# A change to a kernel

A Trainium2 kernel in Tile for eight cores. Each change is traced through the code before it is run; then its result is given, and at the end why.

## The inputs

From the reference program:

~~~python
D_MODEL = 2048
BATCH = 1
SEQ = 256
DEPTH = 2
A_HEADS = 16
A_KV_HEADS = 2
A_HEAD_DIM = 64
WINDOW = 128
B_HEADS = 8
B_HEAD_DIM = 128
CONV_K = 4
DN_CHUNK = 64
C_WIDTH = D_MODEL
C_GROUPS = 8
C_CHUNK = 128
C_GROUP_DIM = C_WIDTH // C_GROUPS
D_FF = -(-8 * D_MODEL // (3 * 256)) * 256
EPS = 1e-6
A_Q = A_HEADS * A_HEAD_DIM
A_KV = A_KV_HEADS * A_HEAD_DIM
B_W = B_HEADS * B_HEAD_DIM
EVEN_IN = A_Q + 2 * A_KV + 4 * B_W + 2 * B_HEADS
MIX_OUT = A_Q + B_W
EVEN_SPLITS = [int(s) for s in np.cumsum([A_Q, A_KV, A_KV, 3 * B_W, B_W, B_HEADS])]
kernel_name = "hybrid_swa_sink_gdn_gmlp_block"
_drawn_inputs = setup_float32
def setup_float32(seed: int = 0) -> dict:
    key = jax.random.key(0)
    ks = jax.random.split(key, 22)
    ne, no = (DEPTH + 1) // 2, DEPTH // 2
    f32 = jnp.float32
    def nrm(k, shape, scale):
        return jax.random.normal(k, shape, f32) * scale
    def gain(k, shape):
        return 1.0 + 0.05 * jax.random.normal(k, shape, f32)
    return {
        "x": nrm(ks[0], (BATCH, SEQ, D_MODEL), 1.0),
        "even_norm": gain(ks[1], (ne, D_MODEL)),
        "even_w_in": nrm(ks[2], (ne, D_MODEL, EVEN_IN), D_MODEL ** -0.5),
        "even_conv": nrm(ks[3], (ne, CONV_K, 3 * B_W), CONV_K ** -0.5),
        "even_a_log": jnp.log(jax.random.uniform(ks[4], (ne, B_HEADS), f32, 1.0, 16.0)),
        "even_dt_bias": nrm(ks[5], (ne, B_HEADS), 0.1),
        "even_sinks": nrm(ks[6], (ne, A_HEADS), 1.0),
        "even_onorm": gain(ks[7], (ne, B_HEAD_DIM)),
        "even_w_out": nrm(ks[8], (ne, MIX_OUT, D_MODEL), MIX_OUT ** -0.5),
        "odd_norm": gain(ks[9], (no, D_MODEL)),
        "odd_w_in": nrm(ks[10], (no, D_MODEL, 2 * C_WIDTH), D_MODEL ** -0.5),
        "odd_ln_g": gain(ks[11], (no, C_WIDTH)),
        "odd_ln_b": nrm(ks[12], (no, C_WIDTH), 0.02),
        "odd_w_s": nrm(ks[13], (no, C_GROUPS, C_CHUNK, C_CHUNK), C_CHUNK ** -0.5),
        "odd_b_s": 1.0 + nrm(ks[14], (no, C_GROUPS, C_CHUNK), 0.1),
        "odd_w_out": nrm(ks[15], (no, C_WIDTH, D_MODEL), C_WIDTH ** -0.5),
        "ffn_norm": gain(ks[16], (DEPTH, D_MODEL)),
        "ffn_w_gate": nrm(ks[17], (DEPTH, D_MODEL, D_FF), D_MODEL ** -0.5),
        "ffn_w_up": nrm(ks[18], (DEPTH, D_MODEL, D_FF), D_MODEL ** -0.5),
        "ffn_w_down": nrm(ks[19], (DEPTH, D_FF, D_MODEL), D_FF ** -0.5),
        "final_norm": gain(ks[20], (D_MODEL,)),
    }
def setup_float32(seed=0):
    import zlib
    import numpy as np
    out = dict(_drawn_inputs(seed))
    spreads = {}
    factors = {'even_dt_bias': 6.187, 'even_sinks': 3.116, 'odd_ln_g': 3.496, 'odd_ln_b': 8.0}
    for name, (base, spread) in spreads.items():
        noise = np.random.default_rng([zlib.crc32(name.encode()), seed]).standard_normal(out[name].shape)
        drawn = base * np.exp(spread * noise) if base else spread * noise
        out[name] = __import__('jax').numpy.asarray(drawn.astype(out[name].dtype))
    for name, factor in factors.items():
        out[name] = (out[name] * factor).astype(out[name].dtype)
    return out
def setup_inputs():
    return {k: jnp.asarray(v).astype(jnp.bfloat16) for k, v in setup_float32(0).items()}
~~~

## The kernel

This version passes the check below. Parts that the changes do not touch are left out, as marked.

~~~python
from contextlib import ExitStack
import ml_dtypes
import numpy as np
import concourse.bass as bass
from concourse import mybir
BF = mybir.dt.bfloat16
F32 = mybir.dt.float32
AF = mybir.ActivationFunctionType
OP = mybir.AluOpType
ALL = ("core_a", "core_b", "hbm")
RG = [list(range(8))]
D = 2048
KT = 16
FF = 704
GW = 2 * FF
EPS = 1e-6
NEG = -1e30
def input_shard_spec():
    return {
        "even_a_log": (None, ALL),
        "even_dt_bias": (None, ALL),
        "even_sinks": (None, ALL),
# ... lines 23 to 41 left out
    m_tstr = np.where(p < f, 0.0, NEG)
    m_lstr = np.where(f < p, 0.0, NEG)
    m_cur = np.where(f <= p, 0.0, NEG)
    s16 = (p // 16 == f // 16) * 1.0
    s32 = (p // 32 == f // 32) * 1.0
    s64 = (p // 64 == f // 64) * 1.0
    tabs = [ident, u, m_tincl, m_lstr, m_tstr, m_cur, s16, s32 - s16, s64 - s32, 1.0 - s64]
    return np.concatenate(tabs, 1).astype(ml_dtypes.bfloat16)
def kernel(tc, ins, outs):
    nc = tc.nc
    out = outs[0]
    out2 = out[0] if len(out.shape) == 3 else out
    x = ins["x"][0]
    d_tab = nc.inline_tensor(_tables(), name="tab")
    mm = nc.tensor.matmul
    V, S, G, T = nc.vector, nc.scalar, nc.gpsimd, nc.tensor
    AXX = mybir.AxisListType.X
    HS = [slice(0, 128), slice(128, 256)]
    with ExitStack() as es:
        cst = es.enter_context(tc.sbuf_pool(name="cst", bufs=1))
        wp = es.enter_context(tc.sbuf_pool(name="wp", bufs=1))
        keep = es.enter_context(tc.sbuf_pool(name="keep", bufs=1))
        tmp = es.enter_context(tc.sbuf_pool(name="tmp", bufs=2))
        nc.scalar.preload_act_table_set("natural_log_exp_and_others")
        rb_att = keep.tile([128, 8, 256], BF, name="rb_att")
        rb_gdn_t = keep.tile([128, 2, 8, 128], BF, name="rb_gdn")
        rb_gdn = [rb_gdn_t[:, h] for h in range(2)]
        rb_h = [keep.tile([128, 8, 2, 128], BF, name=f"rb_h{h}") for h in range(2)]
        rb_ss = [[keep.tile([8, 128], F32, name=f"rb_ss{s}_{h}") for s in range(3)] for h in range(2)]
        rb_rs = [[keep.tile([128, 8, 128], BF, name=f"rb_rs{h}{i}") for i in range(2)] for h in range(2)]
        rb_st = [keep.tile([128, 8, 2], F32, name=f"rb_st{h}") for h in range(2)]
        rb_m = [
            rb_att[:].rearrange("p r (i f) -> p r i f", i=2),
            rb_gdn_t[:].rearrange("p h r f -> p (h r f)").rearrange("p (r i f) -> p r i f", i=2, f=128),
        ]
        rb_f = [[rb_h[h][:].rearrange("p r i f -> p (r i f)").rearrange("p (i r f) -> p i r f", i=2, f=128)[:, i] for i in range(2)] for h in range(2)]
        rb_fs = [keep.tile([128, 8, 3 + h], F32, name=f"rb_fs{h}") for h in range(2)]
        shared = [rb_att[:], rb_gdn_t[:]] + [t[:] for t in rb_st + rb_fs + rb_h]
        shared += [t[:] for h in range(2) for t in rb_ss[h] + rb_rs[h]]
        NSEM = 2 + 2 * (1 + 6 + 3 + 2 + 2 + 1 + 2 + 2 + 1) + 2
        cc = es.enter_context(tc.collective(replica_groups=RG, shared_outs=shared, sems=NSEM))
        sem_it = iter(cc.sems)
        def send(dst, src, repeat=None, rearrange=None):
            s = next(sem_it)
            inc = cc.remote_dma_broadcast_einops(dst, src, remote_sem=s, repeat=repeat, rearrange=rearrange)
            cc.wait_inc(s, inc, acquire=[dst])
        hist, hold = [], []
        def wdma(depth, out, in_):
            i = nc.sync.dma_start(out=out, in_=in_)
            if hold:
                tc.add_manual_dep(
                    i.ins,
                    hold.pop().ins.name,
                    mybir.DependencyInfo(mybir.DependencyClass.Sync, mybir.DependencyReason.DATA),
                    reason="exchange first",
                )
            if len(hist) >= depth:
                tc.add_manual_dep(
                    i.ins,
                    hist[-depth].ins.name,
                    mybir.DependencyInfo(mybir.DependencyClass.Sync, mybir.DependencyReason.DATA),
                    reason="bounded queue",
                )
            hist.append(i)
        st1 = es.enter_context(ExitStack())
        act = st1.enter_context(tc.sbuf_pool(name="act", bufs=1))
        psA = st1.enter_context(tc.psum_pool(name="psA", bufs=2))
        psS = st1.enter_context(tc.psum_pool(name="psS", bufs=5))
        psO = st1.enter_context(tc.psum_pool(name="psO", bufs=1))
        O0 = 4096 * 6 + 2112 + 512
        O1 = O0 + 8192
        O2 = O1 + 5632 * 8
        xn = [wp.tile([128, D], BF, name=f"xn{h}", offset=O2 + 4096 * h) for h in range(2)]
        xT = wp.tile([128, KT, 256], BF, name="xT", offset=O2 + 12288)
        junk = wp.tile([128, D], BF, name="junk", offset=O2 + 8192)
        tab = cst.tile([128, 10, 128], BF, name="tab")
        nc.sync.dma_start(out=xn[0][:], in_=x[0:128, :])
        vecs = cst.tile([48, 128], BF, name="vecs")
        V.memset(vecs[:], 0.0)
        vecs2 = cst.tile([8, 128], BF, name="vecs2")
        ones_b = cst.tile([128, 256], BF, name="ones_b")
        G.memset(ones_b[:], 1.0)
        ident = cst.tile([128, 128], BF, name="ident")
        G.affine_select(out=ident[:], in_=ones_b[:, 0:128], compare_op=OP.is_equal, fill=0.0, base=0, pattern=[[-1, 128]], channel_multiplier=1)
        ones_f = cst.tile([128, 128], F32, name="ones_f")
        V.memset(ones_f[:], 1.0)
        tabf = cst.tile([128, 2, 128], F32, name="tabf")
        G.affine_select(out=tabf[:, 0, :], in_=ones_f[:], compare_op=OP.is_equal, fill=0.0, base=0, pattern=[[-1, 128]], channel_multiplier=1)
        G.affine_select(out=tabf[:, 1, :], in_=ones_f[:], compare_op=OP.is_ge, fill=0.0, base=0, pattern=[[1, 128]], channel_multiplier=-1)
        identf, uf = tabf[:, 0, :], tabf[:, 1, :]
        nc.scalar.dma_start(out=vecs[0:16, :], in_=ins["even_norm"][0].rearrange("(r n) -> r n", n=128))
        gp_small = cst.tile([128, 8], F32, name="gp_small")
        pid = nc.sync.partition_id()
        pid_g = nc.gpsimd.partition_id()
        nc.sync.dma_start(out=xn[1][:], in_=x[128:256, :])
        pid_a = nc.scalar.partition_id()
        conv = ins["even_conv"][0]
        for g in (1, 2, 0):
            nc.scalar.dma_start(out=vecs[28 + 4 * g : 32 + 4 * g, :], in_=conv[:, bass.ds(pid_a * 128 + 1024 * g, 128)])
        nc.gpsimd.dma_start(gp_small[:, 0:1], ins["even_a_log"][0].partition_broadcast(128))
        nc.gpsimd.dma_start(gp_small[:, 1:2], ins["even_dt_bias"][0].partition_broadcast(128))
        nc.gpsimd.dma_start(gp_small[:, 2:4], ins["even_sinks"][0].partition_broadcast(128))
        nc.gpsimd.dma_start(vecs[26:27, :], ins["even_onorm"][:, :])
        xres_n = [act.tile([128, 256], BF, name=f"xresn{h}") for h in range(2)]
        for h in range(2):
            nc.gpsimd.dma_start(xres_n[h][:], x[128 * h : 128 * h + 128, bass.ds(pid_g * 256, 256)])
        win = ins["even_w_in"][0].rearrange("(j p) c -> p j c", p=128)
        grp = {}
        for i, n in ((0, "k"), (1, "v"), (2, "q"), (3, "qa"), (5, "z")):
            grp[n] = wp.tile([128, KT, 128], BF, name=f"w_{n}", offset=4096 * i)
        w_ka = wp.tile([128, KT, 64], BF, name="w_ka", offset=4096 * 4)
        w_vb = wp.tile([128, KT, 64], BF, name="w_vb", offset=4096 * 6)
        w_ab2 = cst.tile([128, KT, 2], BF, name="w_ab2")
        w_ab = wp.tile([128, KT, 16], BF, name="w_ab", offset=4096 * 6 + 2112)
        def ld_grp(n, off):
            for a in range(2):
                wdma(3, grp[n][:, 8 * a : 8 * a + 8, :], win[:, 8 * a : 8 * a + 8, bass.ds(off, 128)])
        wdma(3, w_ab[:], win[:, :, 5376:5392])
        ld_grp("k", pid * 128 + 2304)
        wdma(3, w_vb[:], win[:, :, bass.ds((pid // 4) * 64 + 1152, 64)])
        for n, r, ap in [
            ("ffn_norm", 16, ins["ffn_norm"][0].rearrange("(r n) -> r n", n=128)),
            ("odd_norm", 18, ins["odd_norm"][0].rearrange("(r n) -> r n", n=128)),
            ("ffn_norm", 20, ins["ffn_norm"][1].rearrange("(r n) -> r n", n=128)),
            ("odd_ln_g", 22, ins["odd_ln_g"][0].rearrange("(r n) -> r n", n=128)),
        ]:
            nc.sync.dma_start(vecs2[r - 16 : r - 14, :], ap)
        wdma(3, tab[:], d_tab[:, :].rearrange("p (a b) -> p a b", b=128))
        ld_grp("q", pid * 128 + 1280)
        ld_grp("v", pid * 128 + 3328)
        wdma(3, w_ka[:], win[:, :, bass.ds((pid // 4) * 64 + 1024, 64)])
        ld_grp("qa", pid * 128)
        ld_grp("z", pid * 128 + 4352)
        lnb = cst.tile([2, 256], BF, name="lnb")
        V.memset(lnb[:], 1.0)
        nc.sync.dma_start(lnb[0:1, :], ins["odd_ln_b"][:, :])
        wsn = cst.tile([128, 128], BF, name="wsn")
        nc.sync.dma_start(wsn[:], ins["odd_w_s"][0, 0])
        bsrow = cst.tile([2, 128], BF, name="bsrow")
        nc.sync.dma_start(bsrow[1:2, :], ins["odd_b_s"][0])
        gfin_f = cst.tile([128, 256], F32, name="gfin_f")
        gfin = cst.tile([128, 256], BF, name="gfin")
# ... lines 184 to 187 left out
        w_o0 = wp.tile([128, KT, 256], BF, name="w_o0", offset=O0)
        def gu_tile(off, n):
            return wp.tile([128, 2, GW], BF, name=n, offset=off)
        gu0 = [gu_tile(O1 + 5632 * i, f"gua_{i}") for i in range(8)]
        w_oi = [wp.tile([128, KT, 256], BF, name=f"w_oi{i}", offset=8192 * i) for i in range(2)]
        w_oo = wp.tile([128, KT, 256], BF, name="w_oo", offset=16384)
        def ld_gu(L, gu, depth, sub=range(8)):
            src = [ins[n][L].rearrange("(t k p) c -> t p k c", p=128, k=2) for n in ("ffn_w_gate", "ffn_w_up")]
            for i in sub:
                depth = min(depth, 2 if L == 0 and i > 4 else 3)
                wdma(depth, gu[i][:, :, 0:FF], src[0][i])
                nc.sync.dma_start(out=gu[i][:, :, FF : FF + 64], in_=src[1][i][:, :, 640:FF])
                wdma(depth, gu[i][:, :, FF + 64 : GW], src[1][i][:, :, 0:640])
        def ld_dn(L):
            for i in range(6):
                n = 128 if i < 5 else 64
                for a in range(2):
                    c = slice(1024 * a, 1024 * a + 1024)
                    wdma(4, dn[i][0:n, c], ins["ffn_w_down"][L, 128 * i : 128 * i + n, c])
        def ld_256(t, src, depth, off=None):
            r = src.rearrange("(j p) c -> p j c", p=128)
            for a in range(4):
                s = slice(4 * a, 4 * a + 4)
                wdma(depth, t[:, s, :], r[:, s, :] if off is None else r[:, s, bass.ds(off, 256)])
        ld_256(w_o0, ins["even_w_out"][0], 3)
        ld_gu(0, gu0, 3)
        epsc = cst.tile([128, 1], F32, name="epsc")
        V.memset(epsc[:], EPS)
        zeps = cst.tile([128, 2], F32, name="zeps")
        V.memset(zeps[:, 0:1], 0.0)
        V.memset(zeps[:, 1:2], EPS)
        nhalf = cst.tile([128, 1], F32, name="nhalf")
        V.memset(nhalf[:], -0.5)
        ones8 = cst.tile([8, 128], F32, name="ones8")
# ... lines 222 to 224 left out
        def keep_warm(n):
            p = psS.tile([128, 256], F32, name="ps_s")
            for _ in range(n):
                mm(p[:], ones_b[:, 0:128], ones_b[:], start=True, stop=True)
        warm = psA.tile([128, 256], F32, name="ps_a")
        for i in range(11):
            mm(warm[:], ones_b[:, 0:128], ones_b[:], start=True, stop=True)
        pv = psS.tile([128, 16], BF, name="ps_s")
        T.transpose(pv[:], vecs[0:16, :], ident[0:16, 0:16])
        g_even = cst.tile([128, 16], F32, name="g_even")
        V.tensor_copy(g_even[:], pv[:])
        xps = {}
        for n in ("k", "q", "v"):
            xps[n] = act.tile([128, 259], BF, name=f"xp_{n}")
            if n == "k":
                ka = act.tile([128, 2, 256], BF, name="ka")
# ... lines 241 to 243 left out
        ssx = act.tile([128, 2], F32, name="ssx")
        rx = act.tile([128, 2], F32, name="rx")
        rxd = act.tile([128, 2, 128], F32, name="rxd")
        rx_bc = act.tile([128, 256], F32, name="rx_bc")
        for h in range(2):
            S.activation(junk[:], xn[h][:], AF.Square, accum_out=ssx[:, h : h + 1])
        def x_group(h, b):
            p = psS.tile([128, 4, 128], BF, name="ps_s")
            for i in range(4):
                j = 4 * b + i
                T.transpose(p[:, i, :], xn[h][:, 128 * j : 128 * j + 128], ident[:])
            if h == 0 or b < 3:
                V.tensor_tensor(xT[:, 4 * b : 4 * b + 4, HS[h]], p[:], g_even[:, 4 * b : 4 * b + 4].unsqueeze(2).to_broadcast([128, 4, 128]), op=OP.mult)
            else:
                for i in range(4):
                    j = 4 * b + i
                    S.activation(xT[:, j, HS[h]], p[:, i, :], AF.Copy, scale=g_even[:, j : j + 1])
        G.tensor_copy(w_ab2[:, :, 0:1], w_ab[:, :, bass.ds(pid_g, 1)])
        G.tensor_copy(w_ab2[:, :, 1:2], w_ab[:, :, bass.ds(pid_g + 8, 1)])
        pin = {"k": psA.tile([128, 256], F32, name="ps_a")}
        def inproj_k(h):
            for k in range(KT):
                if h == 0 and k == 8:
                    keep_warm(5)
                mm(pin["k"][:, HS[h]], grp["k"][:, k, :], xT[:, k, HS[h]], start=(k == 0), stop=(k == KT - 1))
# ... lines 269 to 275 left out
        ea = act.tile([128, 1], F32, name="ea")
# ... lines 277 to 281 left out
        ab = act.tile([128, 2, 2], F32, name="ab")
        pab = psS.tile([128, 2, 2], F32, name="ps_s")
        def ab_mm(h):
            for k in range(KT):
                mm(pab[:, h, :], xT[:, k, HS[h]], w_ab2[:, k, :], start=(k == 0), stop=(k == KT - 1))
            V.tensor_scalar(ab[:, 0, h : h + 1], pab[:, h, 1:2], rx[:, h : h + 1], gp_small[:, 1:2], op0=OP.mult, op1=OP.add)
            V.tensor_scalar_mul(ab[:, 1, h : h + 1], pab[:, h, 0:1], rx[:, h : h + 1])
        ab_mm(0)
        inproj_k(0)
        pr = psS.tile([128, 2, 128], F32, name="ps_s")
# ... lines 292 to 294 left out
        pv2 = psS.tile([128, 48], BF, name="ps_s")
        T.transpose(pv2[:], vecs[:, :], ident[0:48, 0:48])
        gv = cst.tile([128, 48], F32, name="gv")
        V.tensor_copy(gv[:], pv2[:])
        g_on = gv[:, 26:27]
        diag = act.tile([128, 12, 128], BF, name="diag")
        def mk_diag(g, eng=V):
            for i in range(4 * g, 4 * g + 4):
                eng.tensor_scalar_mul(diag[:, i, :], ident[:], gv[:, 28 + i : 29 + i])
# ... lines 304 to 306 left out
        def inproj(n, parts=(0, 1, 2, 3)):
            if n not in pin:
                pin[n] = psA.tile([128, 256], F32, name="ps_a")
            for a in parts:
                for k in range(4 * a, 4 * a + 4):
                    mm(pin[n][:], grp[n][:, k, :], xT[:, k, :], start=(k == 0), stop=(k == KT - 1))
            return pin[n]
        def sig(o, c, step):
            if step == 0:
                S.activation(o[:], c[:], AF.Exp, scale=-1.0)
            elif step == 1:
                S.activation(o[:], o[:], AF.Ln, bias=1.0)
            else:
                S.activation(o[:], o[:], AF.Exp, scale=-1.0)
        cs, pcs, sgs = {}, {}, {}
        def conv_x(n):
            xp = xps[n]
            V.tensor_tensor(xp[:, 3:259], pin[n][:], rx_bc[:], op=OP.mult)
        def conv_mm(n, gi):
            pc = psS.tile([128, 256], F32, name="ps_s")
            for i in range(4):
                mm(pc[:], diag[:, 4 * gi + i, :], xps[n][:, i : i + 256], start=(i == 0), stop=(i == 3))
            c = tmp.tile([128, 256], F32, name="sgc", tag="t1k", bufs=6)
            V.tensor_single_scalar(c[:], pc[:], -40.0, op=OP.max)
            pcs[n], sgs[n] = c, tmp.tile([128, 256], F32, name="sgo", tag="t1k", bufs=6)
        def conv_sig(n, step):
            sig(sgs[n], pcs[n], step)
        def conv_out(n):
            o = act.tile([128, 256], BF, name=f"cs_{n}")
            V.tensor_tensor(o[:], pcs[n][:], sgs[n][:], op=OP.mult)
            cs[n] = o
        def l2n(n, scale):
            o = cs[n]
            sq = tmp.tile([128, 256], BF, name="l2sq", tag="th", bufs=8)
            V.tensor_tensor(sq[:], o[:], o[:], op=OP.mult)
            p = psS.tile([128, 256], F32, name="ps_s")
            mm(p[:], ones_b[:, 0:128], sq[:], start=True, stop=True)
            r = tmp.tile([128, 256], F32, name="l2r", tag="t1k", bufs=6)
            S.activation(r[:], p[:], AF.Ln, bias=epsc[:, 0:1])
            S.activation(r[:], r[:], AF.Exp, scale=-0.5)
            return r
        def l2n_out(n, r, scale):
            on = act.tile([128, 256], BF, name=n + "T")
            V.scalar_tensor_tensor(on[:], cs[n][:], scale, r[:], op0=OP.mult, op1=OP.mult)
            return on
        a_raw, b_raw = ab[:, 0, :], ab[:, 1, :]
        le = act.tile([128, 2, 2], F32, name="le")
# ... lines 354 to 357 left out
        sp = act.tile([128, 2], F32, name="sp")
        V.scalar_tensor_tensor(sp[:], a_raw, 0.0, le[:, 0, :], op0=OP.max, op1=OP.add)
        lbeta = act.tile([128, 2], F32, name="lbeta")
        V.scalar_tensor_tensor(lbeta[:], b_raw, 0.0, le[:, 1, :], op0=OP.min, op1=OP.subtract)
        gpos = act.tile([128, 2], F32, name="gpos")
        V.tensor_scalar(gpos[:], sp[:], ea[:, 0:1], -1.0, op0=OP.mult, op1=OP.mult)
        beta = act.tile([128, 2], F32, name="beta")
        S.activation(beta[:], lbeta[:], AF.Exp)
        hT = keep.tile([128, 2, 256], F32, name="hT")
# ... lines 367 to 369 left out
        va = [act.tile([128, 64], BF, name=f"va{h}") for h in range(2)]
        def va_mm(h):
            p = psS.tile([128, 64], F32, name="ps_s")
            for k in range(KT):
                mm(p[:], xT[:, k, HS[h]], w_vb[:, k, :], start=(k == 0), stop=(k == KT - 1))
            return p
        def inproj_ka(parts):
            if "ka" not in pin:
                pin["ka"] = psA.tile([64, 256], F32, name="ps_a")
            for a in parts:
                for k in range(4 * a, 4 * a + 4):
                    mm(pin["ka"][:], w_ka[:, k, :], xT[:, k, :], start=(k == 0), stop=(k == KT - 1))
        pg = psS.tile([128, 2], F32, name="ps_s")
        mm(pg[:], uf, gpos[:], start=True, stop=True)
        ngam = act.tile([128, 2], F32, name="ngam")
        V.tensor_scalar_mul(ngam[:], pg[:], -1.0)
        gamlb = act.tile([128, 2], F32, name="gamlb")
        V.tensor_tensor(gamlb[:], pg[:], lbeta[:], op=OP.add)
        dec, pgl, decD, exs = [], [], [], []
        def pgl_mm(h):
            pp_ = psS.tile([128, 2, 128], F32, name="ps_s")
            mm(pp_[:, 0, :], gpos[:, h : h + 1].to_broadcast([128, 128]), uf, start=True, stop=True)
            mm(pp_[:, 1, :], gpos[:, h : h + 1].to_broadcast([128, 128]), uf, start=True, stop=False)
            mm(pp_[:, 1, :], lbeta[:, h : h + 1].to_broadcast([128, 128]), identf, start=False, stop=True)
            pgl.append(pp_)
        def decay(h):
            ex = act.tile([128, 3, 128], F32, name=f"ex{h}")
            V.scalar_tensor_tensor(ex[:, 0, :], pgl[h][:, 0, :], -1.0, m_lstr, op0=OP.mult, op1=OP.add)
            V.scalar_tensor_tensor(ex[:, 1, :], pgl[h][:, 1, :], ngam[:, h : h + 1], m_tstr, op0=OP.add, op1=OP.add)
            V.scalar_tensor_tensor(ex[:, 2, :], pgl[h][:, 0, :], ngam[:, h : h + 1], m_tincl, op0=OP.add, op1=OP.add)
            exs.append(ex)
        def decay_exp(h):
            ex = exs[h]
            d = act.tile([128, 3, 128], BF, name=f"dec{h}")
            S.activation(d[:, 0, :], ex[:, 0, :], AF.Exp, bias=gamlb[:, h : h + 1])
            S.activation(d[:, 1:3, :], ex[:, 1:3, :], AF.Exp)
            dec.append(d)
        def decay_d(h):
            dD = act.tile([128, 2, 128], BF, name=f"decD{h}")
            V.tensor_tensor(dD[:], dec[h][:, 0:2, :], b16.unsqueeze(1).to_broadcast([128, 2, 128]), op=OP.mult)
            decD.append(dD)
# ... lines 411 to 429 left out
        glast = act.tile([128, 1], F32, name="glast")
        V.tensor_copy(glast[:], pgl[0][:, 0, 127:128])
        kd0 = act.tile([128, 1], F32, name="kd0")
        S.activation(kd0[:], ngam[:, 0:1], AF.Exp, bias=glast[:, 0:1])
        eb = act.tile([128, 2, 128], BF, name="eb")
        S.activation(eb[:], pgl[1][:], AF.Exp)
        AA, DD, XX, LT = [], [], [], []
        for h in range(2):
            p = psS.tile([128, 128], F32, name="ps_s")
            mm(p[:], kT[:, HS[h]], kT[:, HS[h]], start=True, stop=True)
            dd = tmp.tile([128, 2, 128], BF, name="iD", bufs=4)
            V.tensor_tensor(dd[:], p[:].unsqueeze(1).to_broadcast([128, 2, 128]), decD[h][:], op=OP.mult)
            xx = tmp.tile([128, 2, 128], BF, name="iX", bufs=4)
# ... lines 443 to 445 left out
        for h in range(2):
            p = AA[h]
            a = act.tile([128, 128], BF, name=f"A{h}")
            V.tensor_tensor(a[:], p[:], dec[h][:, 1, :], op=OP.mult)
            AA[h] = a
        for h in range(2):
            l = []
            for i, m in enumerate((b32, b64, b128)):
                lt = act.tile([128, 128], BF, name=f"LT{h}{i}")
# ... lines 455 to 459 left out
        pk = psS.tile([128, 128], BF, name="ps_s")
        T.transpose(pk[:], kT[:, 0:128], ident[:])
        kd = act.tile([128, 128], BF, name="kd")
        S.activation(kd[:], pk[:], AF.Copy, scale=kd0[:, 0:1])
        kbg = act.tile([128, 128], BF, name="kbg")
        G.tensor_tensor(kbg[:], kT[:, 128:256], eb[:, 1, :], op=OP.mult)
        wsm = cst.tile([128, 128], BF, name="wsm")
        G.affine_select(out=wsm[:], in_=wsn[:], compare_op=OP.is_ge, fill=0.0, base=0, pattern=[[-1, 128]], channel_multiplier=1)
        dn = [wp.tile([128, D], BF, name=f"dn_{i}", offset=O2 + 4096 * i) for i in range(6)]
        G.memset(dn[5][64:128, :], 0.0)
        att = act.tile([128, 256], BF, name="att")
        sinks = gp_small[:, 2:4]
        nsink = act.tile([128, 2], F32, name="nsink")
        V.tensor_scalar_mul(nsink[:], sinks, -1.0)
        sA = [dict() for _ in range(2)]
        def att_s(h):
            nk = 128 * (h + 1)
            ps = psS.tile([128, 2, 256], F32, name="ps_s")
            mask = tab[:, 5 - h : 6, :].rearrange("p a b -> p (a b)")
            for hd in range(2):
                mm(ps[:, hd, 0:nk], qa[:, HS[h]], ka[:, hd, 0:nk], start=True, stop=False)
                mm(ps[:, hd, 0:nk], ident[:], mask, start=False, stop=True)
            sA[h] = dict(ps=ps, nk=nk)
        def att_a(h):
            ps, nk = sA[h]["ps"], sA[h]["nk"]
            mx = act.tile([128, 8], F32, name=f"mx{h}")
            pr_ = act.tile([128, 2, 256], F32, name=f"prb{h}")
            V.reduce_max(mx[:, 0:2], ps[:, :, 0:nk], axis=AXX)
            V.scalar_tensor_tensor(mx[:, 2:4], mx[:, 0:2], -1.0, nsink[:], op0=OP.mult, op1=OP.min)
            V.tensor_tensor(mx[:, 4:6], sinks, mx[:, 2:4], op=OP.add)
            for hd in range(2):
                S.activation(pr_[:, hd, 0:nk], ps[:, hd, 0:nk], AF.Exp, bias=mx[:, 2 + hd : 3 + hd], accum_out=mx[:, 6 + hd : 7 + hd])
            S.activation(mx[:, 4:6], mx[:, 4:6], AF.Exp)
            sA[h].update(mx=mx, pr=pr_)
        def att_b(h):
            mx, pr_, nk = sA[h]["mx"], sA[h]["pr"], sA[h]["nk"]
            V.tensor_tensor(mx[:, 4:6], mx[:, 4:6], mx[:, 6:8], op=OP.add)
            V.reciprocal(mx[:, 4:6], mx[:, 4:6])
            pb = act.tile([128, 2, 256], BF, name=f"pb{h}")
            for hd in range(2):
                V.tensor_scalar_mul(pb[:, hd, 0:nk], pr_[:, hd, 0:nk], mx[:, 4 + hd : 5 + hd])
            sA[h]["pb"] = pb
        def att_c(h):
            pb = sA[h]["pb"]
            pT = psS.tile([128, 2, 2, 128], BF, name="ps_s")
# ... lines 505 to 507 left out
            pTs = act.tile([128, 2, 2, 128], BF, name=f"pTs{h}")
# ... lines 509 to 514 left out
        def att_d(h):
            pTs = sA[h]["pTs"]
            pav = psS.tile([128, 128], F32, name="ps_s")
            for hd in range(2):
                for b in range(h + 1):
                    mm(pav[64 * hd : 64 * hd + 64, :], va[b][:], pTs[:, hd, b, :], start=(b == 0), stop=(b == h))
            V.tensor_copy(att[:, HS[h]], pav[:])
        def neumann(step):
            pd = [None, None]
            for h in range(2):
                pd[h] = psS.tile([128, 2, 128], F32, name="ps_s")
# ... lines 526 to 529 left out
                d1 = tmp.tile([128, 2, 128], BF, name="iD", bufs=4)
# ... lines 531 to 534 left out
        def neumann_x(step):
            for h in range(2):
                px = psS.tile([128, 2, 128], F32, name="ps_s")
                x0, d1 = XX[h], DD[h]
                mm(px[:, 0, :], x0[:, 1, :], d1[:, 0, :], start=True, stop=True)
                mm(px[:, 1, :], d1[:, 0, :], x0[:, 1, :], start=True, stop=True)
                x1 = tmp.tile([128, 2, 128], BF, name="iX", bufs=4)
                V.tensor_tensor(x1[:], px[:], x0[:], op=OP.add)
                XX[h] = x1
        lx = [None, None]
        def merge_a(step):
            for h in range(2):
                p = psS.tile([128, 128], F32, name="ps_s")
                mm(p[:], LT[h][step][:], XX[h][:, 0, :], start=True, stop=True)
                lx[h] = tmp.tile([128, 128], BF, name="iLX", bufs=4)
                S.copy(lx[h][:], p[:])
        def merge_b(step):
            for h in range(2):
                x0 = XX[h]
                p = psS.tile([128, 2, 128], F32, name="ps_s")
                mm(p[:, 1, :], lx[h][:], x0[:, 1, :], start=True, stop=True)
                if step < 2:
                    mm(p[:, 0, :], x0[:, 1, :], lx[h][:], start=True, stop=True)
                x1 = tmp.tile([128, 2, 128], BF, name="iX", bufs=4)
                sl = slice(0, 2) if step < 2 else slice(1, 2)
                V.tensor_tensor(x1[:, sl, :], x0[:, sl, :], p[:, sl, :], op=OP.subtract)
                XX[h] = x1
# ... lines 562 to 594 left out
        pvv = psS.tile([128, 2, 128], BF, name="ps_s")
        for h in range(2):
            T.transpose(pvv[:, h, :], cs["v"][:, HS[h]], ident[:])
        vb = act.tile([128, 2, 128], BF, name="vb")
# ... lines 599 to 604 left out
        phT = psS.tile([128, 2, 2, 128], BF, name="ps_s")
# ... lines 606 to 608 left out
        pws = psS.tile([128, 8], BF, name="ps_s")
        T.transpose(pws[:], vecs2[:, :], ident[0:8, 0:8])
        gv2 = cst.tile([128, 8], F32, name="gv2")
# ... lines 612 to 614 left out
        hg0 = keep.tile([128, 2, 256], F32, name="hg0")
        def pre_gain0(h):
            for i in range(2):
                G.tensor_scalar_mul(hg0[:, i, HS[h]], hT[:, i, HS[h]], g_ffn[0][:, i : i + 1])
        XT = [XX[h][:, 1, :] for h in range(2)]
        p = psS.tile([128, 128], F32, name="ps_s")
        mm(p[:], XT[0], vb[:, 0, :], start=True, stop=True)
        uA = act.tile([128, 128], BF, name="uA")
# ... lines 623 to 625 left out
        qa = act.tile([128, 256], BF, name="qa")
        pS = psS.tile([128, 128], F32, name="ps_s")
        mm(pS[:], kd[:], uA[:], start=True, stop=True)
        S1 = act.tile([128, 128], BF, name="S1")
# ... lines 630 to 637 left out
        p = psS.tile([128, 128], F32, name="ps_s")
        mm(p[:], kbg[:], S1[:], start=True, stop=True)
        rB = act.tile([128, 128], BF, name="rB")
        V.tensor_tensor(rB[:], vb[:, 1, :], p[:], op=OP.subtract)
        QK = []
        for h in range(2):
            p = psS.tile([128, 128], F32, name="ps_s")
            mm(p[:], kT[:, HS[h]], qT[:, HS[h]], start=True, stop=True)
            a = act.tile([128, 128], BF, name=f"QK{h}")
            V.tensor_tensor(a[:], p[:], dec[h][:, 2, :], op=OP.mult)
            QK.append(a)
        att_s(0)
        inproj("z", (1,))
        p = psS.tile([128, 128], F32, name="ps_s")
        mm(p[:], XT[1], rB[:], start=True, stop=True)
        uB = act.tile([128, 128], BF, name="uB")
        V.tensor_copy(uB[:], p[:])
        qd = act.tile([128, 128], BF, name="qd")
        V.tensor_tensor(qd[:], qT[:, 128:256], eb[:, 0, :], op=OP.mult)
        inproj("z", (2,))
        pot = psO.tile([128, 2, 128], F32, name="po")
        mm(pot[:, 0, :], uA[:], QK[0][:], start=True, stop=True)
        mm(pot[:, 1, :], S1[:], qd[:], start=True, stop=False)
        mm(pot[:, 1, :], uB[:], QK[1][:], start=False, stop=True)
        inproj("z", (3,))
        gsq = tmp.tile([128, 2, 128], BF, name="gsq", tag="th", bufs=8)
        S.activation(gsq[:], pot[:], AF.Square)
        att_a(0)
        zc = tmp.tile([128, 256], F32, name="sgc", tag="t1k", bufs=6)
        zo = tmp.tile([128, 256], F32, name="sgo", tag="t1k", bufs=6)
        zs = act.tile([128, 256], F32, name="zs")
        V.tensor_tensor(zs[:], pin["z"][:], rx_bc[:], op=OP.mult)
        V.tensor_single_scalar(zc[:], zs[:], -40.0, op=OP.max)
        att_s(1)
        pn = psS.tile([128, 256], F32, name="ps_s")
        mm(pn[:], ones_b[:, 0:128], gsq[:].rearrange("p a b -> p (a b)"), start=True, stop=True)
        gr = tmp.tile([128, 256], F32, name="gr", tag="t1k", bufs=6)
        S.activation(gr[:], pn[:], AF.Ln, scale=1.0 / 128, bias=epsc[:, 0:1])
        att_b(0)
        sig(zo, zc, 0)
        sig(zo, zc, 1)
        att_c(0)
        sig(zo, zc, 2)
        S.activation(gr[:], gr[:], AF.Exp, scale=-0.5)
        att_a(1)
        keep_warm(1)
        att_d(0)
        send(rb_att[:, :, HS[0]], att[:, HS[0]], repeat="R p f -> S p R f")
        go = act.tile([128, 256], F32, name="go")
        V.scalar_tensor_tensor(go[:], pot[:].rearrange("p a b -> p (a b)"), g_on, zs[:], op0=OP.mult, op1=OP.mult)
        V.tensor_tensor(go[:], go[:], gr[:], op=OP.mult)
        keep_warm(4)
        att_b(1)
        att_c(1)
        for h in range(2):
            gs = act.tile([128, 128], BF, name=f"gs{h}")
            last = V.tensor_tensor(gs[:], go[:, HS[h]], zo[:, HS[h]], op=OP.mult)
            send(rb_gdn[h], gs[:], repeat="R p f -> S p R f")
        keep_warm(2)
        att_d(1)
        send(rb_att[:, :, HS[1]], att[:, HS[1]], repeat="R p f -> S p R f")
        keep_warm(9)
        def pre_gain(h, gain):
            for i in range(2):
                S.activation(hg0[:, i, HS[h]], hT[:, i, HS[h]], AF.Copy, scale=gain[:, i : i + 1])
        nc.scalar.preload_act_table_set("gelu_and_others")
        ms.__exit__(None, None, None)
        hold.append(last)
        ld_dn(0)
        st1.close()
        psA = es.enter_context(tc.psum_pool(name="psB", bufs=5))
        psS = es.enter_context(tc.psum_pool(name="psT", bufs=3))
        wq = es.enter_context(tc.sbuf_pool(name="wq", bufs=1))
        a_t = [wq.tile([128, 6, 128], BF, name=f"a_{h}") for h in range(2)]
        for h in range(2):
            G.memset(a_t[h][64:128, 5, :], 0.0)
        rs_t = [wq.tile([128, 2, 8, 128], BF, name=f"rs_{h}") for h in range(2)]
        gu1 = [gu_tile(O0, "gub_0")]
        gu1 += [wq.tile([128, 2, GW], BF, name=f"gub_{i}") for i in range(1, 5)]
        gu1 += [gu_tile(O1 + 5632 * i, f"gub_{i}") for i in range(5, 8)]
        ld_256(w_oi[0], ins["odd_w_in"][0], 4, pid * 256 + 2048)
        ld_256(w_oi[1], ins["odd_w_in"][0], 4, pid * 256)
        ld_256(w_oo, ins["odd_w_out"][0], 4)
        ld_gu(1, gu1, 3)
        sqt = {}
        def publish(h, i, gain, src):
            sb = tmp.tile([128, 128], BF, name="hg", tag="tq", bufs=6)
            V.scalar_tensor_tensor(sb[:], src, gain[:, i : i + 1], hg0[:, i, HS[h]], op0=OP.mult, op1=OP.add)
            send(rb_h[h][:, :, i, :], sb[:], repeat="R p f -> S p R f")
            V.tensor_tensor(hT[:, i, HS[h]], hT[:, i, HS[h]], src, op=OP.add)
            if i == 0:
                sqt[h] = tmp.tile([128, 2, 128], BF, name="hsq", tag="th", bufs=8)
            S.activation(sqt[h][:, i, :], hT[:, i, HS[h]], AF.Square)
        def publish_ss(h, stage, next_gain):
            p = psS.tile([128, 128], F32, name="ps_s")
            for i in range(2):
                mm(p[:], ones_b[:, 0:128], sqt[h][:, i, :], start=(i == 0), stop=(i == 1))
            sr = tmp.tile([1, 128], F32, name="hsr", tag="th", bufs=8)
            S.copy(sr[:], p[0:1, :])
            send(rb_ss[h][stage][:], sr[:], repeat="R p f -> S (R p) f")
            if next_gain is not None:
                pre_gain(h, next_gain)
        def rstd_col(h, stage):
            p = psS.tile([128, 1], F32, name="ps_s")
            mm(p[:], rb_ss[h][stage][:], ones8[:, 0:1], start=True, stop=True)
            c = tmp.tile([128, 1], F32, name="rcol")
            V.tensor_single_scalar(c[:], p[:], EPS, op=OP.add)
            G.tensor_tensor(c[:], c[:], nhalf[:], op=OP.pow)
            return c
        def rstd_dg(c):
            dg = tmp.tile([128, 128], F32, name="rdg", tag="th", bufs=8)
            V.tensor_scalar_mul(dg[:], identf, c[:, 0:1])
            return dg
        def rstd_bc(dg):
            p = psS.tile([128, 128], F32, name="ps_s")
            mm(p[:], ones_f[:], dg[:], start=True, stop=True)
            r = tmp.tile([128, 128], F32, name="rbc", tag="th", bufs=8)
            S.copy(r[:], p[:])
            return r
        KO = [2 * r + i for i in range(2) for r in range(8)]
        def w_out(h, ms_=(0, 1)):
            for m in ms_:
                p = psA.tile([128, 128], F32, name="ps_a")
                for k in [*range(8, KT), *range(8)]:
                    rhs = rb_att[:, k, HS[h]] if k < 8 else rb_gdn[h][:, k - 8, :]
                    mm(p[:], w_o0[:, k, 128 * m : 128 * m + 128], rhs, start=(k == 8), stop=(k == 7))
                publish(h, m, g_ffn[0], p[:])
        QL = [
            [(0, 0), (0, 128), (1, 0), (1, 128)],
            [(0, 256), (0, 384), (1, 256), (1, 384)],
            [(0, 512), (0, 640), (1, 512)],
        ]
        def gu_w(gu, k, g, c):
            t = gu[k // 2]
            c += g * (FF + 64)
            return t[:, k % 2, c : c + 128]
        rr = {}
        def gu_mm(h, gu, q, pgu, idx, ks=range(KT)):
            rb = rb_h[h][:].rearrange("p r i f -> p (r i) f")
            for i in idx:
                g, c = QL[q][i]
                for n in ks:
                    k = KO[n]
                    mm(pgu[:, i, :], gu_w(gu, k, g, c), rb[:, k, :], start=(n == 0), stop=(n == KT - 1))
        def gu_start(q):
            return psA.tile([128, 4, 128], F32, name="ps_a")
        def gu_epi(h, q, pgu, mid=None):
            a = a_t[h]
            r = rr[h]
            n = len(QL[q])
            sc = tmp.tile([128, 4, 128], F32, name="ffs", tag="t2k", bufs=3)
            V.tensor_tensor(sc[:, 0:n], pgu[:, 0:n], r[:].unsqueeze(1).to_broadcast([128, n, 128]), op=OP.mult)
            sg = tmp.tile([128, 2, 128], F32, name="ffg", tag="t1k", bufs=6)
# ... lines 791 to 793 left out
            if q == 2:
                us = tmp.tile([64, 128], F32, name="ffu", tag="th", bufs=8)
# ... lines 796 to 802 left out
        def gu_q0(h, gu, ss=None):
            pgu = gu_start(0)
            gu_mm(h, gu, 0, pgu, (0,))
            if ss is not None:
                ss()
            gu_mm(h, gu, 0, pgu, (1, 2, 3))
            return pgu
        def gu_q1(h, gu, stage, p0, mid=None):
            pgu = gu_start(1)
            dg = rstd_dg(rstd_col(h, stage))
            gu_mm(h, gu, 1, pgu, (0, 1))
            if mid is not None:
                mid()
            rr[h] = rstd_bc(dg)
            gu_epi(h, 0, p0)
            gu_mm(h, gu, 1, pgu, (2, 3))
            return pgu
        def gu_q(h, gu, q):
            pgu = gu_start(q)
            gu_mm(h, gu, q, pgu, range(len(QL[q])))
            return pgu
        dnp = {}
        def dn_mm(h, i, q, ks, last):
            a = a_t[h]
            if ks[0] == 0:
                dnp[i, q] = psA.tile([128, 4, 128], F32, name="ps_a")
# ... lines 829 to 838 left out
        def dn_cp(h, i, q, later=False):
            dst = rs_t[h][:, i, 4 * q : 4 * q + 4, :]
            if q == 0:
                V.tensor_copy(dst, dnp[i, q][:])
            else:
                S.copy(dst, dnp[i, q][:])
                if i == 1 or not later:
                    dn_send(h, i)
        def dn_send(h, i):
            send(rb_rs[h][i][:], rs_t[h][:, i], rearrange="R p S f -> S p R f")
        def dn_i0(h, last=False, early=False):
            for q in range(2):
                dn_mm(h, 0, q, (0, 1, 2, 3), last)
            if early:
                dn_mm(h, 1, 0, (0, 1, 2, 3), last)
            for q in range(2):
                dn_mm(h, 0, q, (4, 5), last)
                dn_cp(h, 0, q, early)
        def dn_i1(h, q, last=False, early=False):
            dn_mm(h, 1, q, (4, 5) if early else (0, 1, 2, 3, 4, 5), last)
            dn_cp(h, 1, q)
        def tree(h, i, dst):
            r = rb_rs[h][i]
            t4 = tmp.tile([128, 4, 128], BF, name="rt4", tag="t1k", bufs=6)
            V.tensor_tensor(t4[:], r[:, 0:4], r[:, 4:8], op=OP.add)
            t2_ = tmp.tile([128, 2, 128], BF, name="rt2", tag="th", bufs=8)
            V.tensor_tensor(t2_[:], t4[:, 0:2], t4[:, 2:4], op=OP.add)
            V.tensor_tensor(dst, t2_[:, 0], t2_[:, 1], op=OP.add)
        wsT = cst.tile([128, 128], BF, name="wsT")
        cpl = cst.tile([128, 2, 128], F32, name="cpl")
        G.tensor_scalar_mul(gfin_f[:], gfin[:], float(np.sqrt(D)))
        def odd_w(step):
            if step == 0:
                p = psS.tile([128, 128], BF, name="ps_s")
                T.transpose(p[:], wsm[:], ident[:])
                V.tensor_copy(wsT[:], p[:])
            elif step == 1:
                p = psS.tile([1, 128], F32, name="ps_s")
                mm(p[:], ones_b[:, 0:1], wsT[:], start=True, stop=True)
                V.tensor_copy(bsrow[0:1, :], p[:])
            else:
                p = psS.tile([128, 2, 128], F32, name="ps_s")
# ... lines 881 to 883 left out
        def odd_v(h, epi):
            rb = rb_h[h][:].rearrange("p r i f -> p (r i) f")
            pv_ = psA.tile([128, 256], F32, name="ps_a")
# ... lines 887 to 892 left out
            v = wq.tile([128, 256], F32, name=f"v{h}")
            sts = tmp.tile([128, 2], F32, name="sts")
            S.activation(v[:], pv_[:], AF.Gelu, scale=rn[:, 0:1], accum_out=sts[:, 0:1])
            jk = tmp.tile([128, 256], BF, name="jk", tag="th", bufs=8)
# ... lines 897 to 899 left out
        def odd_ln(h, v):
            sm = tmp.tile([128, 2], F32, name="sm2")
            V.tensor_reduce(out=sm[:], in_=rb_st[h][:].rearrange("p r f -> p f r"), axis=AXX, op=OP.add)
            mu = tmp.tile([128, 4], F32, name="mu")
            V.scalar_tensor_tensor(mu[:, 0:2], sm[:], 1.0 / D, zeps[:], op0=OP.mult, op1=OP.add)
            V.scalar_tensor_tensor(mu[:, 2:3], mu[:, 0:1], mu[:, 0:1], mu[:, 1:2], op0=OP.mult, op1=OP.subtract)
            V.tensor_scalar(mu[:, 3:4], mu[:, 2:3], -1.0, EPS, op0=OP.mult, op1=OP.max)
            G.tensor_tensor(mu[:, 3:4], mu[:, 3:4], nhalf[:], op=OP.pow)
            return mu
        def odd_vh(v, mu):
            vh = tmp.tile([128, 256], BF, name="vh", tag="th", bufs=8)
            V.tensor_scalar(vh[:], v[:], mu[:, 0:1], mu[:, 3:4], op0=OP.subtract, op1=OP.mult)
            return vh
        def odd_u(h, rn):
            rb = rb_h[h][:].rearrange("p r i f -> p (r i) f")
            us_ = []
            for m in range(2):
                pu = psA.tile([128, 128], F32, name="ps_a")
# ... lines 918 to 921 left out
                u = tmp.tile([128, 128], F32, name="ou", tag="ou", bufs=4)
# ... lines 923 to 926 left out
        def odd_mix(h, us_, vh):
            pm = psS.tile([128, 2, 128], F32, name="ps_s")
            for m in range(2):
                mm(pm[:, m, :], vh[:, 128 * m : 128 * m + 128], wsT[:], start=True, stop=True)
            for m in range(2):
                mx_ = tmp.tile([128, 128], F32, name="mxd", tag="th", bufs=8)
                mo = tmp.tile([128, 128], BF, name="mo", tag="tq", bufs=6)
                V.scalar_tensor_tensor(mx_[:], pm[:, m, :], g_ln[:, m : m + 1], cpl[:, m, :], op0=OP.mult, op1=OP.add)
                V.tensor_tensor(mo[:], mx_[:], us_[m][:], op=OP.mult)
                send(rb_m[h][:, :, m, :], mo[:], repeat="R p f -> S p R f")
        def odd_out(h):
            rb = rb_m[h].rearrange("p r i f -> p (r i) f")
            for m in range(2):
                p = psA.tile([128, 128], F32, name="ps_a")
                for n, k in enumerate(KO):
                    mm(p[:], w_oo[:, k, 128 * m : 128 * m + 128], rb[:, k, :], start=(n == 0), stop=(n == KT - 1))
                publish(h, m, g_ffn[1], p[:])
        def token_major(h):
            p = psS.tile([128, 2, 128], F32, name="ps_s")
            for i in range(2):
                T.transpose(p[:, i, :], hT[:, i, HS[h]], identf)
            t = wq.tile([128, 2, 128], F32, name=f"hn{h}")
            S.copy(t[:], p[:])
            return t
        fs_t = {}
        def last_pre(h, hn):
            p = []
            for c, n in ((0, 128), (128, 64), (192, 64)):
                t = psS.tile([128, n], F32, name="ps_s")
                mm(t[:], identf, hn[:].rearrange("p i f -> p (i f)")[:, c : c + n], start=True, stop=False)
                p.append(t)
            return p
        def last_tail(h, i, src, c, n, dst, last):
            if h not in fs_t:
                fs_t[h] = tmp.tile([128, 3 + h], F32, name=f"fs{h}")
                V.memset(fs_t[h][:, 2 + h : 3 + h], D * EPS / 8)
            hf = tmp.tile([128, 128], BF, name="hf", tag="th", bufs=8)
            V.tensor_tensor(hf[:, 0:n], src, gfin_f[:, c : c + n], op=OP.mult)
            send(dst, hf[:, 0:n], repeat="R p f -> S p R f")
            jk = tmp.tile([128, 128], BF, name="jk", tag="th", bufs=8)
            S.activation(jk[:, 0:n], src, AF.Square, accum_out=fs_t[h][:, i : i + 1])
            if last:
                send(rb_fs[h][:], fs_t[h][:], repeat="R p f -> S p R f")
        def last_sum(h, hn, i):
            t1 = tmp.tile([128, 128], F32, name="rt1", tag="th", bufs=8)
            tree(h, i, t1[:])
            V.tensor_tensor(hn[:, i, :], hn[:, i, :], t1[:], op=OP.add)
            last_tail(h, i, hn[:, i, :], 128 * i, 128, rb_f[h][i], i == 1)
# ... lines 975 to 977 left out
        def dn_piece(j):
            for e in range(2):
                p = psA.tile([128, 4, 64], F32, name="ps_a")
                for k in range(6):
                    w = dn[k][:].rearrange("p (r s f) -> p s r f", s=4, f=64)[:, 2 + j, 4 * e : 4 * e + 4]
                    mm(p[:], a_t[1][:, k, :], w, start=(k == 0), stop=(k == 5))
                if e == 0:
                    V.tensor_copy(rs_p[:, j, 0:4], p[:])
                else:
                    S.copy(rs_p[:, j, 4:8], p[:])
            send(rb_p[:, j], rs_p[:, j], rearrange="R p S f -> S p R f")
        def last_acc(i, acc):
            if i == 0:
                src, r, c, n, dst = acc[0][:], rb_rs[1][0], 0, 128, rb_f[1][0]
            else:
                src, r, c, n, dst = acc[i][:], rb_p[:, i - 1], 64 + 64 * i, 64, rf_p[:, i - 1]
            for k in range(8):
                mm(src, ident[:], r[:, k, :], start=False, stop=(k == 7))
            last_tail(1, i, src, c, n, dst, i == 2)
        def last_rstd(h):
            s1 = tmp.tile([128, 1], F32, name="s1")
            V.tensor_reduce(out=s1[:], in_=rb_fs[h][:].rearrange("p r f -> p (r f)"), axis=AXX, op=OP.add)
            G.tensor_tensor(s1[:], s1[:], nhalf[:], op=OP.pow)
            return s1
        def last_out(h, s1):
            of = rs_t[h][:].rearrange("p i r f -> p (i r f)").rearrange("p (r i f) -> p r i f", i=2, f=128)
            def scale(eng, lo, hi):
                parts = [(of[:, lo:hi, 0, :], rb_f[h][0][:, lo:hi])]
                if h == 0:
                    parts.append((of[:, lo:hi, 1, :], rb_f[h][1][:, lo:hi]))
                else:
                    parts.append((of[:, lo:hi, 1, :].rearrange("p r (j f) -> p j r f", j=2), rf_p[:, :, lo:hi]))
                for d, r in parts:
                    if eng is V:
                        V.tensor_scalar_mul(d, r, s1[:, 0:1])
                    else:
                        S.activation(d, r, AF.Copy, scale=s1[:, 0:1])
            def store(q, lo, hi):
                q.dma_start(out=out2[128 * h : 128 * h + 128, 256 * lo : 256 * hi], in_=of[:, lo:hi].rearrange("p r i f -> p (r i f)"))
# ... lines 1017 to 1023 left out
        def odd_begin(h):
            t1 = tmp.tile([128, 2, 128], F32, name="rt1", tag="t1k", bufs=6)
            for i in range(2):
                tree(h, i, t1[:, i, :])
                publish(h, i, g_odd, t1[:, i, :])
        def odd_stage(h, gu, stage, ho):
# ... lines 1030 to 1039 left out
            gu_epi(ho, 2, pgu2)
            dn_i0(ho, gu is gu1, True)
        with tc.manual_schedule(engines={mybir.EngineType.PE, mybir.EngineType.Pool, mybir.EngineType.DVE, mybir.EngineType.Activation}):
            pq = {}
# ... lines 1044 to 1064 left out
            hn0 = token_major(0)
            pq[0] = gu_q0(0, gu1)
            odd_stage(1, gu1, 2, 0)
            odd_out(1)
            dn_send(0, 0)
# ... lines 1070 to 1072 left out
            hn1 = token_major(1)
            pq[1] = gu_q0(1, gu1)
            for i in range(2):
                last_sum(0, hn0, i)
            gu_epi(1, 1, gu_q1(1, gu1, 2, pq[1]))
            p2 = gu_q(1, gu1, 2)
            s1 = last_rstd(0)
            gu_epi(1, 2, p2)
# ... lines 1081 to 1089 left out
~~~

## The check

Each version is built for the chip and then run in the instruction-level simulator with its race detector on. The run must end, and the outputs must be finite and agree with the reference within bounds. A version can fail by a data race, a semaphore race, a deadlock, NaN or inf, wrong values, a read of memory that it has not written, or a refusal by the build. The simulator fills memory that was never written with NaN and refuses most reads of bytes that still belong to an earlier tile. Tile gives a tile its slot at its first write; tiles of one tag take their slots in the order in which the code first writes them, while other ready work may be reordered; a deadlock over slots is found when the kernel is built.

## Change 1, to the kernel above

~~~diff
--- before.py
+++ after.py
@@ -109,7 +109,7 @@
         psS = st1.enter_context(tc.psum_pool(name="psS", bufs=5))
         psO = st1.enter_context(tc.psum_pool(name="psO", bufs=1))
         O0 = 4096 * 6 + 2112 + 512
-        O1 = O0 + 8192
+        O1 = O0 + 8640
         O2 = O1 + 5632 * 8
         xn = [wp.tile([128, D], BF, name=f"xn{h}", offset=O2 + 4096 * h) for h in range(2)]
         xT = wp.tile([128, KT, 256], BF, name="xT", offset=O2 + 12288)
@@ -712,9 +712,9 @@
         for h in range(2):
             G.memset(a_t[h][64:128, 5, :], 0.0)
         rs_t = [wq.tile([128, 2, 8, 128], BF, name=f"rs_{h}") for h in range(2)]
-        gu1 = [gu_tile(O0, "gub_0")]
-        gu1 += [wq.tile([128, 2, GW], BF, name=f"gub_{i}") for i in range(1, 5)]
-        gu1 += [gu_tile(O1 + 5632 * i, f"gub_{i}") for i in range(5, 8)]
+        gu1 = [gu_tile(24576 + 5632 * i, f"gub_{i}") for i in range(2)]
+        gu1 += [wq.tile([128, 2, GW], BF, name=f"gub_{i}") for i in range(2, 7)]
+        gu1 += [gu_tile(O1 + 5632 * i, f"gub_{i}") for i in range(7, 8)]
         ld_256(w_oi[0], ins["odd_w_in"][0], 4, pid * 256 + 2048)
         ld_256(w_oi[1], ins["odd_w_in"][0], 4, pid * 256)
         ld_256(w_oo, ins["odd_w_out"][0], 4)
~~~

### Trace

1. Hunks.
 - Hunk 1: `O1 = O0 + 8640` instead of `O0 + 8192`. It moves `gu0`, `O2`, `xn`, `xT`, `junk`, `dn` and the last `gub` tile, all in pool `wp`.
 - Hunk 2: `gub_0` and `gub_1` go to `wp` offsets 24576 and 30208; `gub_2` to `gub_6` are allocated from `wq`; only `gub_7` stays at `O1 + 5632 * 7`. No PSUM bank or semaphore changes, and the list still has 2 + 5 + 1 = 8 tiles in index order.

2. Offsets. O0 = 24576 + 2112 + 512 = 27200. O1 was 35392 and is now 35840. O2 = O1 + 45056, formerly 80448, now 80896. One `gu_tile` is 2 × 1408 × 2 = 5632 bytes. `w_o0` takes 27200–35392, so it ends 448 bytes below O1 and meets no `gu0` tile. `xT` ends at O2 + 20480 = 101376. `dn` ends at O2 + 24576 = 105472, which is the new extent of `wp`.

3. Do the two moved tiles overlap something live? `gub_0` takes 24576–30208 and `gub_1` takes 30208–35840, ending exactly at O1. `w_oo`, at 16384, is 8192 bytes long and ends at 24576, so it does not touch `gub_0`. The earlier tenants below `gub_0` are `w_vb` (24576–26624), `w_ab` (26688–27200) and the start of `w_o0`; below `gub_1` lies only the rest of `w_o0`. `w_vb` is read in `va_mm` and `w_ab` by the two `G.tensor_copy` into `w_ab2`, both first-stage work. `w_o0` is read in `w_out`, needed before layer 0's FFN. Tile holds the new writes for those reads, since the tiles come from the same pool.

4. Could that waiting close a cycle on the sync queue? Order there is `ld_256` of `w_oi[0]`, `w_oi[1]`, `w_oo`, then `ld_gu(1, gu1, 3)`. Trip i = 0 waits on `w_vb`, `w_ab` and `w_o0`; i = 1 on `w_o0`; i = 2 to 6 on no earlier `wp` tile; i = 7 on `gu0[7]`. `w_out` needs the exchanges and `w_o0`, both independent of layer 1's weights. `gu0[7]` is read by layer 0's `gu_mm`, whose weights were queued earlier. Fewer waits than with three tiles over `gu0`; no cycle appears in the printed lines.

5. Does `wq` still fit beside the other open pools? `st1.close()` frees `act`, but `cst`, `wp`, `keep` and `tmp` stay open. Bytes per partition, small tiles rounded to 32:
 - `wp`: 105472.
 - `keep`: `rb_att` 4096, `rb_gdn` 4096, `rb_h` 8192, `rb_ss` 6 × 512 = 3072, `rb_rs` 4 × 2048 = 8192, `rb_st` 128, `rb_fs` 224, `hT` 2048, `hg0` 2048; total 32096.
 - `tmp`: `t1k` 6144, `th` 4096, `iD` 2048, `iX` 2048, `iLX` 1024, `tq` 1536, `t2k` 6144, `ou` 2048, seven small names at two buffers 448; total 25536.
 - `cst`: `tab` 2560; `vecs`, `vecs2` 512; `ones_b` 512; `ident` 256; `ones_f` 512; `tabf` 1024; `gp_small`, `w_ab2` 96; `lnb` 512; `wsn`, `bsrow` 512; `gfin_f`, `gfin` 1536; `epsc`, `zeps`, `nhalf` 96; `ones8` 512; `g_even`, `gv`, `gv2` 288; `wsm`, `wsT` 512; `cpl` 1024; total 10464.
 - `wq`: `a_t` 3072, `rs_t` 8192, five `gub` 28160, `v0` and `v1` 2048, `hn0` and `hn1` 2048; total 43520.

6. Sum: 105472 + 32096 + 25536 + 10464 + 43520 = 217088. The Trainium skill's SBUF page puts usable space near 208 KiB per partition, 224 less a 16 KiB descriptor scratch: 212992. The overrun is 4096 bytes. The earlier version, with four `gub` tiles in `wq` and `wp` at 105024, sums to 211008, leaving 1984 bytes; the growth is 5632 + 448 = 6080. Left-out lines can add tiles but cannot shrink these printed ones.

7. Can something listed be shared? `iD`, `iX` and `iLX` are used only in the first stage, yet they are tags of `tmp`, which was entered on `es` and is still open. `rb_f` and `rb_m` were counted as views, with no bytes. The `wq` names differ, hence have separate slots with `bufs=1`. No double count remains.

8. Weighing: the overlays and the load order hold up. The fifth `wq` weight tile does not fit under the stated capacity, and that would be met at allocation, before any instruction runs. The doubt is the exact capacity the builder applies. The forecast is a refusal for lack of SBUF space.

Verdict before the run: the build refuses it (chance of passing: 17 in 100).

### Result

The version was refused by the build.

~~~text
ValueError: Not enough space for pool "wq" with 42.5 kb per partition, max_allocated=0 in MemoryType.SB. There was 38.34375 kb per partition left
Pool allocated at kernel.py:805
~~~

## Trying a fix

Steps 5, 6 and 8 found it. The message's 42.5 kb for "wq" is step 5's 43520 bytes, with five `gub` tiles; 38.34375 kb left is 39264. The overrun is 4256, so one 5632-byte tile must leave `wq`; `gub_6` can return over `gu0[6]`.

~~~diff
--- before.py
+++ after.py
@@ -714,6 +714,6 @@
         rs_t = [wq.tile([128, 2, 8, 128], BF, name=f"rs_{h}") for h in range(2)]
         gu1 = [gu_tile(24576 + 5632 * i, f"gub_{i}") for i in range(2)]
-        gu1 += [wq.tile([128, 2, GW], BF, name=f"gub_{i}") for i in range(2, 7)]
-        gu1 += [gu_tile(O1 + 5632 * i, f"gub_{i}") for i in range(7, 8)]
+        gu1 += [wq.tile([128, 2, GW], BF, name=f"gub_{i}") for i in range(2, 6)]
+        gu1 += [gu_tile(O1 + 5632 * i, f"gub_{i}") for i in range(6, 8)]
         ld_256(w_oi[0], ins["odd_w_in"][0], 4, pid * 256 + 2048)
         ld_256(w_oi[1], ins["odd_w_in"][0], 4, pid * 256)
~~~

With four weight tiles `wq` needs 37888 bytes, 1376 below the 39264 left, and `wp` keeps its extent. The list still has eight tiles in order. `gub_0` and `gub_1` keep their new places; `gub_6` waits only for layer 0's reads of `gu0[6]`, as before the change. What remains is a fault hidden by the refusal, such as an ordering cycle from the early overlays over `w_vb`, `w_ab` and `w_o0`; none appears in printed lines. Chance of passing: 91 in 100.

The patched version passed the check.

The run confirms that the pools now fit and that both early overlays pass the simulator; the patched version was not run on a chip. The patch cures the fault and gives up `gub_6` in `wq`. "must leave `wq`" is too strong: ending `iD`, `iX` and `iLX` with `st1` would free 5120 bytes, untested. "waits only for layer 0's reads" leaves out the waits that `wdma` adds.

## Why change 1 failed

The deciding rule, from the message, is that the whole of a pool must fit the space left per partition. Before the change `wq` held four weight tiles and `wp` ended 448 bytes lower, which left 1824 bytes spare. The build refuses this version, so no program exists and nothing reaches a chip.

The trace in hindsight. The forecast was right for the right cause. Steps 5 and 6 decided it, and step 5's total for `wq` is exact.

Step 6 has two false numbers. "The overrun is 4096 bytes": it is 43520 − 39264 = 4256. "leaving 1984 bytes": the reported space plus the 448 bytes gives 39712, less 37888, so 1824. The first is 160 too small and the second 160 too large.

Step 8's doubt about capacity is settled by the 39264 bytes reported. Steps 3 and 4 reach no run in the refused version; the patched version keeps the same `gub_0` and `gub_1` placement and passes the simulator.

To carry over. When a change moves a tile from a fixed-offset overlay into a pool of its own, add up that pool and every other pool still open, including growth from shifted offsets, against the space per partition.
